# A change to a kernel

A Trainium2 kernel in raw Bass. Each change is traced through the code before it is run; then its result is given, and at the end why.

## The inputs

From the reference program:

~~~python
D_MODEL = 2048
BATCH = 1
SEQ = 256
DEPTH = 2
CTX_LEN = 256
GRID_W = 64
N_EVEN = (DEPTH + 1) // 2
N_ODD = DEPTH // 2
ADA_CHUNKS = 6
NORM_EPS = 1e-6
A_WIDTH = D_MODEL // 2
A_HEAD_DIM = 64
A_HEADS = A_WIDTH // (2 * A_HEAD_DIM)
ROPE_BASE = 10000.0
Q_BLOCK = 128
B_WIDTH = D_MODEL - A_WIDTH
B_HEAD_DIM = 64
B_HEADS = B_WIDTH // B_HEAD_DIM
DECAY_LORA = 64
ICLR_LORA = 64
GATE_LORA = 160
GN_EPS = 64e-5
B_COLS = 3 * B_WIDTH + 2 * DECAY_LORA + 2 * ICLR_LORA + GATE_LORA
IN_COLS = 3 * A_WIDTH + B_COLS
CONV_WIDTH = 31
CONV_CH = D_MODEL
D_FF = 4 * D_MODEL
kernel_name = 'hybrid_diffattn_rwkv7_conformer_dit'
~~~

The reference program's inputs, by name, type and shape:

~~~text
x: float32 [1, 256, 2048]
c: float32 [1, 2048]
ctx: float32 [1, 256, 2048]
c_ctx: float32 [2048]
ada_w: float32 [2, 2048, 12288]
ada_b: float32 [2, 12288]
norm1_g: float32 [2, 2048]
norm2_g: float32 [2, 2048]
mlp_w1: float32 [2, 2048, 8192]
mlp_w2: float32 [2, 8192, 2048]
mix_in_w: float32 [1, 2048, 6560]
mix_out_w: float32 [1, 2048, 2048]
q_norm_g: float32 [1, 64]
k_norm_g: float32 [1, 64]
lambda_q1: float32 [1, 64]
lambda_k1: float32 [1, 64]
lambda_q2: float32 [1, 64]
lambda_k2: float32 [1, 64]
subln_g: float32 [1, 128]
shift_mu: float32 [1, 3488]
decay_w0: float32 [1, 2, 1024]
decay_up: float32 [1, 2, 64, 1024]
iclr_a0: float32 [1, 2, 1024]
iclr_up: float32 [1, 2, 64, 1024]
gate_up: float32 [1, 160, 1024]
k_k: float32 [1, 1024]
k_a: float32 [1, 1024]
r_k: float32 [1, 16, 64]
gn_w: float32 [1, 1024]
gn_b: float32 [1, 1024]
conv_pw1_w: float32 [1, 2048, 4096]
conv_pw1_b: float32 [1, 4096]
conv_dw_w: float32 [1, 31, 2048]
conv_dw_b: float32 [1, 2048]
conv_ln_g: float32 [1, 2048]
conv_ln_b: float32 [1, 2048]
conv_pw2_w: float32 [1, 2048, 2048]
conv_pw2_b: float32 [1, 2048]
~~~

## The kernel

This version passes the check below. Parts that the changes do not touch are left out, as marked.

~~~python
from contextlib import ExitStack
import itertools
import numpy as np
import concourse.bass as bass
from concourse import mybir
ALU = mybir.AluOpType
ACT = mybir.ActivationFunctionType
F32 = mybir.dt.float32
F32R = mybir.dt.float32r
AX_X = mybir.AxisListType.X
P = 128
D = 2048
KT = D // P
SEQ = 256
TOK = 512
# ... lines 16 to 20 left out
HEADS = 8
HD = 64
# ... lines 23 to 28 left out
TAPS = 31
# ... lines 30 to 73 left out
class Steps:
    def __init__(self, eng, sem):
        self.eng, self.sem, self.base, self.n = eng, sem, 0, 0
    def inc(self, ins):
        ins.then_inc(self.sem, 1)
        self.n += 1
    def wait(self):
        self.eng.wait_ge(self.sem, self.base + self.n)
    def link(self, ins):
        self.inc(ins)
        self.wait()
# ... lines 85 to 96 left out
(C_MR, C_MK, C_MV, C_A0, C_A1, C_KK, C_KA, C_RK, C_GW, C_GB) = range(10)
C_HR, C_OR, C_OKA = 10, 13, 16
# ... lines 99 to 109 left out
class Pass:
    def __init__(self, reg, off):
        self.reg, self.off = reg, off
    def n(self, per, c=0):
        return self.reg * per + (self.off * per + c)
    def ds(self, n, first=0):
        return bass.ds(self.reg * n + (self.off * n + first), n)
    def next(self):
        return Pass(self.reg, self.off + 1)
    def last(self):
        return Pass(self.reg, self.off - 1)
# ... lines 121 to 128 left out
        sb("blk", P, P)
        sb("table", P, HEADS, C_N)
        sb("cur", P, C_N)
# ... lines 132 to 144 left out
        sb("t12", P, 2, TOK)
        sb("a", P, 2, TOK)
        sb("kd", P, 2, TOK)
        sb("lw", P, 2, 4, P)
# ... lines 149 to 190 left out
def build_trunk(nc, a, out):
    with ExitStack() as top:
        def sb(stack, name, shape, dt=F32):
            return stack.enter_context(nc.sbuf_tensor(name, shape, dt))
        def sem(name):
            return top.enter_context(nc.semaphore(name))
# ... lines 197 to 199 left out
        ps = top.enter_context(nc.psum_tensor("ps", [P, 8, NB], F32))
# ... lines 201 to 207 left out
        part = line[:, 2:4, :]
# ... lines 209 to 211 left out
        ident = sb(top, "ident_t", [P, P])
# ... lines 213 to 222 left out
        epsc = sb(top, "epsc", [P, 2])
# ... lines 224 to 253 left out
        rw, at = rwkv_memory(nc)
# ... lines 255 to 288 left out
        dve_s, act_s = sem("dve_steps"), sem("act_steps")
# ... lines 290 to 298 left out
        def send(sp, src, n, before, between=None):
# ... lines 300 to 349 left out
        def pe_product(pe, m, groups, before_chunk=None, bank_free=None):
            for c in range(NCH):
# ... lines 352 to 355 left out
                for g, (stationary, wc, x_hi, x_lo, dst, opens) in enumerate(groups):
                    if c == 0 and bank_free:
                        bank_free(g)
                    for kk in range(CHUNK):
                        k = c * CHUNK + kk
                        first, last = k == 0, k == KT - 1
# ... lines 362 to 387 left out
        def pe_transposes(pe, n0, src, tiles):
            per = NB // (tiles * P)
            for i in range(KT // per):
# ... lines 391 to 393 left out
                for j in range(per):
                    for t in range(tiles):
                        k = i * per + j
                        o = (j * tiles + t) * P
                        tr = pe.transpose(ps[:, n % 4, o:o + P], src[:, t, k * P:(k + 1) * P], ident[:, :])
                tr.then_inc(tr_ps, 1)
        def pe_first_turns(pe, k0, k1):
            for k in range(k0, k1):
                if k >= 4:
                    pe.wait_ge(xt_ok, k - 3)
                for t in range(4):
                    tr = pe.transpose(ps[:, k % 4, t * P:(t + 1) * P], xn4[:, t, k * P:(k + 1) * P], ident[:, :])
                tr.then_inc(tr_ps, 1)
# ... lines 407 to 410 left out
        def dve_first_columns(dve, steps, p):
            dve.wait_ge(col_ps, 2 * p + 2)
            for st in range(2):
                for o in (4 * p, 16 + 4 * p):
                    ins = nc.vector.tensor_tensor(mcol[:, 32 * st + o:32 * st + o + 4], ps[:, 6, COLS + 32 * st + o:COLS + 32 * st + o + 4],
# ... lines 416 to 419 left out
            steps.wait()
# ... lines 421 to 424 left out
            steps.wait()
# ... lines 426 to 466 left out
        def act_deviation(act, steps, q):
            squares_at[q] = steps.base + steps.n
            act.wait_ge(norm_sum, q)
            nc.scalar.activation(small[:, 4:6], small[:, 0:2], ACT.Sqrt, scale=1.0 / D, bias=epsc[:, 0:1]).then_inc(norm_std, 1)
# ... lines 471 to 506 left out
        def act_stats(act, q, x, xn, tiles):
# ... lines 508 to 511 left out
            nc.scalar.activation(small[:, 4:4 + tiles], small[:, 0:tiles], ACT.Sqrt, scale=1.0 / D,
                                 bias=epsc[:, 0:1]).then_inc(norm_std, 1)
# ... lines 514 to 532 left out
        def gate_bias(pool, l, c):
            pool.dma_start(gate[:, :], a["ada_b"][l:l + 1, c * D:(c + 1) * D].to_broadcast([P, D])).then_inc(gate_in, 16)
        def gate_part(pool, n, l, c, g):
# ... lines 536 to 538 left out
            pool.dma_start(gate[:, :], mod_d[l, g:g + 1, c * D:(c + 1) * D].to_broadcast([P, D]), accum_op=ALU.add).then_inc(gate_in, 16)
# ... lines 540 to 596 left out
        def piece_step(dve, n):
            b, k = divmod(n, KT)
            acc, scale = macc[b % 3], s32[:, k, 0:1]
            dve.wait_ge(piece_in[n % M_BUF], 16 * (n // M_BUF + 1))
            if k == 0:
                if b >= 3:
                    dve.wait_ge(mrow_ps, b - 2)
                nc.vector.tensor_scalar(acc, piece[n % M_BUF], scale, None, ALU.mult).then_inc(macc_ok, 1)
# ... lines 605 to 650 left out
        def turn_root(act, n):
# ... lines 652 to 654 left out
            nc.scalar.activation(turn_std, turn_ss, ACT.Sqrt, scale=1.0 / HD, bias=epsc[:, 0:1]).then_inc(at_std, 1)
# ... lines 656 to 660 left out
        def turn_rows(dve, steps, n):
# ... lines 662 to 681 left out
            steps.wait()
            steps.link(nc.vector.tensor_tensor(groups, groups, over(cos), ALU.mult))
            nc.vector.tensor_tensor(rows, rows, turn[:, :, :], ALU.add).then_inc(at_rp, 1)
        def turn_tables(dve, steps):
            dve.wait_ge(at_cst, 16 * 9)
            halves = lambda t, h: t.rearrange("p t (x h d) -> p t x h d", h=2, d=HD // 4)[:, :, :, h, :]
            for cos, sin, gain in ((cos_q, sin_q, gain_q), (cos_k, sin_k, gain_k)):
# ... lines 689 to 693 left out
                steps.wait()
        def lambda_sums(dve, steps):
# ... lines 696 to 699 left out
            steps.wait()
# ... lines 701 to 710 left out
        rws = {n: sem("rw_" + n) for n in (
            "cst", "cst2", "lora", "init", "in", "gin", "k", "sq", "nrm_ps", "nrm", "a_ps", "a", "z_ps", "lw",
            "cum_ps", "cum", "v", "prod", "tr_ps", "tr", "sc_ps", "sc", "mb", "mt_d", "mbt_ps", "mt_a", "z_lev", "zz", "off_ps", "off_a", "off_d", "th", "th1",
            "rh_ps", "rh", "u_ps", "u", "o_ps", "o", "st_ps", "sp", "epi_ps", "om", "sqo", "pr",
            "g_ps", "y", "bv", "khd")}
        ZB, MB, GB, NTB = [0, 3], [7, 4], [6, 2], [4, 7]
        NT_DVE = 2 * (LEVELS - 1)
        NS = 2 * LEVELS
        SCB = [7, 2, 6, 0, 1, 3, 4, 7, 2, 6, 1, 3, 4, 7, 2, 6]
        late_half = lambda d: slice((1 - d) * HB, (2 - d) * HB)
        own_half = lambda d: slice(d * HB, (d + 1) * HB)
        def pair_scores(b):
            return rw["scl"] if b else rw["scc"]
        TRB = [3, 6, 0, 1, 3]
# ... lines 725 to 730 stand in the diff
        LAT = [False, False, True, True]
        def bc(x, n):
            return x.rearrange("p d (o t) -> p d o t", o=1).to_broadcast([P, x.shape[1], n, x.shape[2]])
# ... lines 734 to 740 left out
        def rwkv_pool(pool, first):
            R = rw["rkv"]
            def load_inputs(x):
# ... lines 744 to 749 left out
                pool.dma_start(R[:, 0, 1, 1:SEQ + 1], rwkv_d[x.ds(P), SEQ:TOK]).then_inc(rws["in"], 16)
# ... lines 751 to 769 left out
        def act_lora_loads(act):
            for j, r0 in enumerate((WL0, AL0)):
                act.dma_start(lora_in[:, j, :, 1:SEQ + 1], rwkv_d[r0:r0 + P, :].rearrange("p (s t) -> p s t", s=2)).then_inc(rws["lora"], 16)
            act.dma_start(gate_rows[:, 0, 1:SEQ + 1], rwkv_d[GL0:GL0 + P, SEQ:TOK]).then_inc(rws["lora"], 16)
            act.dma_start(gate_rows[0:32, 1, 1:SEQ + 1], rwkv_d[GL0 + P:GL0 + GATE, SEQ:TOK]).then_inc(rws["lora"], 16)
        def act_lora_squash(act):
            W = rws
            act.wait_ge(W["init"], 1)
            nc.scalar.activation(rw["th"][:, 0, :], rw["t12"][:, 0, :], ACT.Tanh).then_inc(W["cst2"], 1)
# ... lines 779 to 781 left out
            nc.scalar.activation(rw["sg"][:, 0, :], rw["t12"][:, 1, 0:SEQ], ACT.Sigmoid).then_inc(W["cst2"], 1)
            nc.scalar.activation(rw["sg"][0:32, 1, :], rw["t12"][0:32, 1, SEQ:TOK], ACT.Sigmoid).then_inc(W["cst2"], 1)
# ... lines 784 to 791 left out
                    src = src.rearrange("p (l d n) -> p l d n", l=LEVELS, d=2)
                act.dma_start(dst, src).then_inc(rws["cst"], 16)
        def rwkv_act(act, steps, attention):
# ... lines 795 to 801 stand in the diff
                    nc.scalar.activation(rw["a"][:, d, :], ps[:, prep_bank(x, d), :], ACT.Sigmoid,
                                         bias=rw["cur"][:, C_A0 + d:C_A0 + d + 1]).then_inc(W["a"], 1)
            def decays(x):
                for d in range(2):
# ... lines 806 to 813 stand in the diff
                    act.wait_ge(W["cum_ps"], x.n(4, n + 1))
                    src = ps[:, prep_bank(x, 5 + n), 0:2 * (P + 1)].rearrange("p (t s) -> p t s", t=2)
                    nc.scalar.activation(rw["ep"][:, d, 2 * pr:2 * pr + 2, :], src, ACT.Exp, scale=-C_DECAY)
                    nc.scalar.activation(rw["en"][:, d, 2 * pr:2 * pr + 2, :], src, ACT.Exp, scale=C_DECAY).then_inc(W["cum"], 1)
            def turned(x):
                for n, dst in enumerate([rw["vt"][:, :, :], rw["kht"][:, 0, :, :], rw["bht"][:, 0, :, :],
                                         rw["kht"][:, 1, :, :], rw["bht"][:, 1, :, :]]):
# ... lines 821 to 831 stand in the diff
                    h = own_half(e)
                    ins = nc.scalar.activation(rw["zz"][h, b, :, :].rearrange("p (i c) s -> p i c s", c=2),
                                               pair_scores(b)[h, :, :, h].rearrange("p c i s -> p i c s"), ACT.Copy)
                ins.then_inc(W["zz"], 1)
            def corners(x, h):
                act.wait_ge(W["off_ps"], x.n(8, h + 1))
                nc.scalar.activation(rw["nt"][:, h, :, :], ps[:, NTB[h], 0:4 * HB].rearrange("p (c s) -> p c s", c=4), ACT.Copy,
                                     scale=-1.0).then_inc(W["off_a"], 1)
# ... lines 840 to 853 left out
            def corner_out(x, b):
                act.wait_ge(W["off_ps"], x.n(8, 6 + 2 * b))
# ... lines 856 to 862 stand in the diff
                    level_values(x, k)
                    if k >= NT_DVE - 2:
# ... lines 865 to 869 left out
            def scan(x, last):
                for c in range(4):
# ... lines 872 to 884 left out
                    elif c == 2:
                        if not last:
                            exponentials(x.next(), (0, 1))
                    else:
                        if not last:
                            exponentials(x.next(), (2, 3))
# ... lines 891 to 899 stand in the diff
                scan(x, last)
            p0 = Pass(0, 0)
            def norm_and_exponentials():
                key_norm(p0)
                exponentials(p0, range(4))
            attention(lambda: rates(p0), lambda: decays(p0), norm_and_exponentials)
# ... lines 906 to 913 left out
        def dve_tables(dve, steps):
            W, V = rws, nc.vector
            R, T, cur = rw["rkv"], rw["table"], rw["cur"]
# ... lines 917 to 921 left out
            steps.wait()
# ... lines 923 to 930 left out
            steps.wait()
# ... lines 932 to 936 left out
            steps.wait()
        def dve_lora(dve, steps, part):
            W, V = rws, nc.vector
            R, T, cur = rw["rkv"], rw["table"], rw["cur"]
# ... lines 941 to 946 left out
            if part == 0:
                dve.wait_ge(W["lora"], 64)
                shift(two(rw["t12"][:, 0, :]), lora_in[:, 0, :, :], two(kd0), cur[:, 0:1], cur[:, 4:5]).then_inc(W["init"], 1)
                dve.wait_ge(W["init"], 1)
            elif part == 1:
                steps.inc(shift(two(rw["al"][:, :]), lora_in[:, 1, :, :], two(kd0), cur[:, 1:2], cur[:, 5:6]))
                steps.wait()
            elif part == 2:
                steps.inc(shift(rw["t12"][:, 1, 0:SEQ], gate_rows[:, 0, :], kd0[:, 0:SEQ], cur[:, 2:3], cur[:, 6:7]))
                steps.wait()
            else:
                shift(rw["t12"][0:32, 1, SEQ:TOK], gate_rows[0:32, 1, :], kd0[0:32, 0:SEQ], cur[0:32, 3:4], cur[0:32, 7:8]).then_inc(W["init"], 1)
# ... lines 959 to 963 left out
        def rwkv_dve(dve, steps, attention):
            W = rws
            V = nc.vector
            R, T, cur = rw["rkv"], rw["table"], rw["cur"]
            two = lambda x: x.rearrange("p (s t) -> p s t", s=2)
            kd0 = rw["kd"][:, 0, :]
            t12 = rw["t12"]
# ... lines 971 to 979 left out
            def shift_half(dst, n):
                steps.wait()
                steps.inc(V.tensor_scalar(dst, dst, cur[:, C_HR + n:C_HR + n + 1], None, ALU.mult))
            def shift_mix(dst, src, tmp, n):
                steps.wait()
# ... lines 985 to 1003 left out
            def shift_value(x, part):
                if part == 0:
                    steps.wait()
                    shift_sum(two(kd1), R[:, 2, :, :])
                elif part == 1:
# ... lines 1009 to 1031 stand in the diff
                dve.wait_ge(W["cum"], x.n(4, 2 * d + 2))
                en = rw["en"][:, d, :, IN[d]:IN[d] + P]
                steps.inc(V.tensor_tensor(rw["kh"][:, d, :, :], four(rw["kd"][:, d, :]), en, ALU.mult))
                steps.wait()
                V.tensor_tensor(rw["bh"][:, d, :, :], four(rw["a"][:, d, :]), en, ALU.mult).then_inc(W["khd"], 1)
            def scaled_queries(x):
                for d in range(2):
                    ep = rw["ep"][:, d, :, :]
                    steps.inc(V.tensor_tensor(rw["kx"][:, d, :, 0, :], four(rw["kk"][:, :]), ep[:, :, EX[d]:EX[d] + P], ALU.mult))
                    if d == 1:
                        steps.wait()
                    ins = V.tensor_tensor(rw["kx"][:, d, 2:4, 1, :], two(rw["r"][:, :]), ep[:, 2:4, IN[d]:IN[d] + P], ALU.mult)
                    if d == 0:
                        steps.inc(ins)
                ins.then_inc(W["prod"], 1)
            def chunk_decays(x):
                for c in range(3):
                    for d in range(2):
                        ins = V.tensor_tensor(rw["pm"][:, d, c, 0:1], rw["ep"][:, d, SCAN[d][c], EN[d]:EN[d] + 1],
                                              rw["en"][:, d, SCAN[d][c + 1], ST[d]:ST[d] + 1], ALU.mult)
                        steps.inc(ins)
            def mask_scores(x, c):
                for inst in range(4):
# ... lines 1055 to 1057 left out
                    if LAT[c]:
                        ins = V.tensor_tensor(rw["scl"][:, c - 2, inst, :].rearrange("p (q t) -> p q t", q=4),
                                              ps[:, SCB[n], :].rearrange("p (q t) -> p q t", q=4), m, ALU.mult)
                    else:
                        ins = V.tensor_tensor(rw["scc"][:, c, inst, :].rearrange("p (q t) -> p q t", q=2),
# ... lines 1063 to 1077 left out
            def own_blocks(x, b):
                dve.wait_ge(W["z_lev"], x.n(NS, NS - 1 + b))
                h = own_half(1)
                V.tensor_copy(rw["tt"][h, 2 * b:2 * b + 2, :, h].rearrange("p c i s -> p i c s"),
                              ps[h, ZB[b], :].rearrange("p (i c s) -> p i c s", c=2, s=HB)).then_inc(W["off_d"], 1)
            def turned_blocks(x, b):
                dve.wait_ge(W["off_ps"], x.n(8, 4 + 3 * b))
                V.tensor_copy(rw["zt"][:, b, :, :], ps[:, MB[b], 0:4 * HB].rearrange("p (j s) -> p j s", s=HB)).then_inc(W["off_d"], 1)
            def corner_out(x, b):
                dve.wait_ge(W["off_ps"], x.n(8, 6 + 2 * b))
# ... lines 1088 to 1103 stand in the diff
            def with_bonus(x):
                steps.wait()
                dve.wait_ge(W["bv"], x.n(1, 1))
                steps.inc(V.tensor_tensor(t12[:, 0, 0:SEQ], t12[:, 0, 0:SEQ], rw["bv"][:, :], ALU.add))
            def gated(x):
                steps.wait()
                dve.wait_ge(W["g_ps"], x.n(1, 2))
                V.tensor_tensor(yT[:, x.ds(1, HEADS), :], t12[:, 0:1, 0:SEQ], ps[:, EPI:EPI + 1, 0:SEQ], ALU.mult).then_inc(W["y"], 1)
            def bonus_sum(x):
                steps.inc(V.tensor_copy(rw["gn"][:, :], cur[:, C_GW:C_GB + 1]))
                steps.inc(V.tensor_tensor(t12[:, 1, 0:SEQ], rw["kd"][:, 0, SEQ:TOK], rw["kd"][:, 1, SEQ:TOK], ALU.add))
            def bonus_product(x):
                steps.wait()
# ... lines 1117 to 1143 stand in the diff
                    elif k == 7:
                        bonus_product(x)
                    elif k == 8:
                        chunk_decays(x)
                    elif k == 9:
# ... lines 1149 to 1167 left out
            def scan(x, last):
                for c in range(4):
                    dve.wait_ge(W["u_ps"], x.n(4, c + 1))
                    V.tensor_tensor(rw["u"][:, :, :], ps[:, 6, 0:4 * HD].rearrange("p (t s) -> p t s", t=4), rw["rh"][:, :, :],
# ... lines 1172 to 1179 stand in the diff
                    if c:
                        steps.link(V.tensor_tensor(new, src, old, ALU.add))
                        src = new
# ... lines 1183 to 1187 left out
                        corner_out(x, 1)
                    if c == 0 and not last:
                        dve.wait_ge(W["bv"], x.n(1, 1))
# ... lines 1191 to 1200 stand in the diff
            def outputs(x):
                dve.wait_ge(W["o_ps"], x.n(2, 2))
                steps.link(V.tensor_tensor(rw["o"][:, P:SEQ], ps[:, 2, 0:P], rw["o"][:, P:SEQ], ALU.add))
                V.tensor_tensor(rw["o"][:, 0:P], ps[:, 2, P:SEQ], rw["o"][:, 0:P], ALU.add).then_inc(W["o"], 1)
            def body(x, first, last):
# ... lines 1206 to 1217 stand in the diff
                    current(p0)
# ... lines 1219 to 1228 stand in the diff
            scaled_keys(p0, 0)
            scaled_keys(p0, 1)
            scaled_queries(p0)
            body(p0, True, False)
            for i in range(1, HEADS - 1):
# ... lines 1234 to 1241 stand in the diff
            gated(p7)
        def rwkv_pe(pe, attention):
            W = rws
            R = rw
            half = lambda h: slice(h * HD, (h + 1) * HD)
            def rates(x, bank_free):
                pe.wait_ge(W["in"], x.n(96, 96))
                bank_free()
                for d in range(2):
                    pe.matmul(ps[:, prep_bank(x, d), :], R["aup"][half(d), :], R["al"][half(d), :], start=True, stop=True).then_inc(W["a_ps"], 1)
            def decays(x, d):
                pe.wait_ge(W["a"], x.n(2, d + 1))
                for t in range(4):
                    mm = pe.matmul(ps[:, prep_bank(x, 2 + d), t * P:(t + 1) * P], R["th"][0:HD + 1, d, t * P:(t + 1) * P], R["wup"][0:HD + 1, d, :],
                                   start=True, stop=True)
# ... lines 1257 to 1264 stand in the diff
                if n == 1:
                    pe.wait_ge(W["nrm"], x.n(1, 1))
                if n >= 2:
                    pe.wait_ge(W["cum"], x.n(4, n - 1))
# ... lines 1269 to 1272 left out
            def turn(x, n):
# ... lines 1274 to 1277 left out
                if n == 4:
                    pe.wait_ge(W["tr"], x.n(5, 1))
                d, src = (n - 1) // 2, R["kh"] if n % 2 else R["bh"]
                for t in range(4):
                    tile = R["v"][:, t * P:(t + 1) * P] if n == 0 else src[:, d, t, :]
                    tr = pe.transpose(ps[:, TRB[n], t * P:(t + 1) * P], tile, ident[:, :])
                tr.then_inc(W["tr_ps"], 1)
            def scores(x, c, first):
                if c == 0:
                    pe.wait_ge(W["prod"], x.n(1, 1))
                    pe.wait_ge(W["tr"], x.n(5, 3))
                if c == 1:
                    pe.wait_ge(W["tr"], x.n(5, 5))
# ... lines 1291 to 1299 left out
            def free_of_scores(x, b):
                pe.wait_ge(W["sc"], x.n(16, max(m for m in range(16) if SCB[m] == b) + 1))
# ... lines 1302 to 1342 left out
            def corner_half(x, b):
                pe.wait_ge(W["zz"], x.n(NS + 2, NS + 1 + b))
                pe.wait_ge(W["off_d"], x.n(6, 1 + b))
# ... lines 1346 to 1363 left out
            def corner(x, b):
                pe.wait_ge(W["off_a"], x.n(6, 3 + b))
                pe.wait_ge(W["off_d"], x.n(6, 3 + 2 * b))
# ... lines 1367 to 1374 left out
            def mean(x):
                pe.wait_ge(W["o"], x.n(2, 2))
# ... lines 1377 to 1383 stand in the diff
                pe.matmul(ps[:, EPI, 0:SEQ], R["gup"][:, 0, :], R["sg"][:, 0, :], start=True, stop=False)
                pe.matmul(ps[:, EPI, 0:SEQ], R["gup"][0:32, 1, :], R["sg"][0:32, 1, :], start=False, stop=True).then_inc(W["g_ps"], 1)
            def bonus(x):
                pe.wait_ge(W["pr"], x.n(1, 1))
                pe.wait_ge(W["y"], x.n(1, 1))
# ... lines 1389 to 1401 stand in the diff
                for k in range(1, NS):
                    if k >= NT_DVE:
                        turn_last(x, k - NT_DVE)
                    if k < NT_DVE:
                        update(x, k)
                    if k in (2, 3):
# ... lines 1408 to 1413 stand in the diff
                update(x, NS - 1)
                corner_half(x, 0)
# ... lines 1416 to 1423 left out
            def outputs_of(c):
# ... lines 1425 to 1432 left out
                mm.then_inc(W["o_ps"], 1)
            def scan(x, last):
# ... lines 1435 to 1437 left out
                for c in range(4):
# ... lines 1439 to 1448 left out
                    if c == 0 and not last:
                        rates(x.next(), bonus_read)
                    elif c == 1:
                        if not last:
                            decays(x.next(), 1)
# ... lines 1454 to 1459 stand in the diff
                    if c % 2 == 0:
                        pe.wait_ge(W["off_a"], x.n(6, 5 + c // 2))
                        pe.wait_ge(W["off_d"], x.n(6, 4 + c))
# ... lines 1463 to 1479 left out
                            pe.wait_ge(W["o"], x.n(2, 1))
                        outputs_of(c)
# ... lines 1482 to 1491 stand in the diff
                if not last:
                    for n in range(5):
                        turn(x.next(), n)
            def body(x, first, last):
                inverse(x, first)
                scan(x, last)
            p0, p7 = Pass(0, 0), Pass(0, HEADS - 1)
            def first_rates():
# ... lines 1500 to 1503 left out
                rates(p0, lambda: pe.wait_ge(at_e, 4 * HEADS))
            def first_decays():
                decays(p0, 0)
                decays(p0, 1)
            def first_norm():
                key_norm(p0)
                decay_sums(p0, 0)
# ... lines 1511 to 1516 stand in the diff
            body(p0, True, False)
            for i in range(1, HEADS - 1):
                body(Pass(0, i), False, False)
            body(p7, False, True)
# ... lines 1521 to 1526 stand in the diff
        M_MLP1 = M_PW2 + 4
        B_OFF = Q_ALL
# ... lines 1529 to 1563 left out
        def late_step(dve, n):
            b, k = divmod(n, KT)
            acc, scale = lacc[:, b % 2, :], cvec[:, 3, k:k + 1]
            dve.wait_ge(late_in[n % L_BUF], 16 * (n // L_BUF + 1))
            if k == 0:
                if b >= 2:
                    dve.wait_ge(mrow_ps, ADA_M + b - 1)
                nc.vector.tensor_scalar(acc, lpiece[n % L_BUF], scale, None, ALU.mult).then_inc(macc_ok, 1)
# ... lines 1572 to 1645 left out
        def act_rest(act, steps):
# ... lines 1647 to 1683 left out
            for n in range(8):
# ... lines 1685 to 1689 left out
                for j in range(4):
                    src = ps[:, 4 + 2 * (n % 2) + j // 2, (j % 2) * SEQ:(j % 2 + 1) * SEQ]
                    bias = col_of("pw1b", (n % 2) * KT + 4 * b + j)
# ... lines 1693 to 1708 left out
            nc.scalar.activation(tmpa[:, 0, 0:SEQ], ps[:, 7, 0:SEQ], ACT.Sqrt, scale=1.0 / D, bias=epsc[:, 0:1]).then_inc(cstd_ok, 1)
# ... lines 1710 to 1723 left out
        def dve_rest(dve, steps):
            V = nc.vector
            stage_end(dve, 3)
            def modulation_columns():
# ... lines 1728 to 1730 left out
                steps.wait()
# ... lines 1732 to 1734 left out
                steps.wait()
# ... lines 1736 to 1809 left out
            def tap(f, t):
# ... lines 1811 to 1813 left out
                else:
                    dve.wait_ge(steps.sem, done[f])
                    ins = V.scalar_tensor_tensor(out=cu[:, f, :], in0=x, scalar=wt, in1=cu[:, f, :], op0=ALU.mult, op1=ALU.add)
                steps.inc(ins)
                done[f] = steps.base + steps.n
            def convolved():
                steps.wait()
# ... lines 1821 to 2066 left out
        def _(act):
# ... lines 2068 to 2114 left out
            A = at
# ... lines 2116 to 2124 left out
            def exponentials(i, ns):
                for n in ns:
# ... lines 2127 to 2129 left out
                    nc.scalar.activation(A["e"][:, n, :], ps[:, SC_BANKS[n], :], ACT.Exp, scale=HD ** -0.5,
                                         bias=A["st"][:, 28 + n:29 + n], accum_out=A["st"][:, 32 + n:33 + n]).then_inc(at_e, 1)
# ... lines 2132 to 2147 left out
            def attention(first_rates, first_decays, first_exponentials):
                keys(0)
                for n in range(HEADS + 1):
                    if n < HEADS:
                        exponentials(n, (0, 1, 2))
                    if n:
                        first_turned(n - 1)
                    if n == HEADS:
                        first_decays()
                    if n < HEADS:
                        exponentials(n, (3,))
                    if n:
                        squares(n - 1)
                    if n + 1 < HEADS:
                        keys(n + 1)
                    if n:
                        root(n - 1)
                    if n == 5:
                        act_lora_squash(act)
                    elif n == 3:
                        act_constant_loads(act)
                    if n == HEADS:
                        first_exponentials()
                    if n < HEADS:
                        act_ada(act, 0, (n + Q_AT) * NB, n + Q_AT, 0, n * 16, 0)
                    if n == HEADS - 1:
                        first_rates()
# ... lines 2175 to 2177 left out
        def _(dve):
# ... lines 2179 to 2238 left out
            A = at
# ... lines 2240 to 2282 left out
            def attention(first_rows, first_keys, first_unit_keys):
                queries(0)
                for n in range(HEADS + 1):
                    if n < HEADS:
                        maxima(n)
                    if n >= 2:
                        rows_out(n - 2)
                    if n:
                        second_turned(n - 1)
                    if n == HEADS:
                        first_keys()
                    if n < HEADS:
                        first_map(n)
                        second_map(n)
                    if n + 1 < HEADS:
                        queries(n + 1)
                    if n:
                        outputs(n - 1)
                    if 1 <= n <= 4:
                        dve_lora(dve, steps, n - 1)
                    elif 5 <= n <= 7:
                        first_rows(n)
                    if n == 6:
                        dve_lora_ones(dve)
                rows_out(HEADS - 1)
                first_unit_keys()
# ... lines 2309 to 2311 left out
        def _(pe):
# ... lines 2313 to 2315 left out
            for q in range(ADA_A):
                for c in range(NCH):
                    pe_ada_chunk(pe, q, q, c, q % 2, q - 1 if q >= 2 else None)
                if q == 1:
# ... lines 2320 to 2325 left out
                    for k in range(KT):
                        tr = pe.transpose(ps[:, 7, k * TAPS:(k + 1) * TAPS], dwr[:, k * P:(k + 1) * P], ident[0:TAPS, 0:TAPS])
# ... lines 2328 to 2359 left out
            A = at
            def turned(i):
# ... lines 2362 to 2371 left out
                for t in range(4):
                    tr = pe.transpose(ps[:, 0, t * P:(t + 1) * P], k[:, t, :], ident[:, :])
                tr.then_inc(at_tp, 1)
                for t in range(2):
                    tr = pe.transpose(ps[:, 1, t * P:(t + 1) * P], q[:, t, :], ident[:, :])
# ... lines 2377 to 2387 left out
            def maps_turned(i):
                for t in range(2):
                    pe.wait_ge(at_p, i * 2 + (t + 1))
                    for k in range(4):
                        tr = pe.transpose(ps[:, k // 2, (k % 2) * SEQ + t * P:(k % 2) * SEQ + (t + 1) * P],
# ... lines 2393 to 2405 left out
            def outputs_turned(i):
                pe.wait_ge(at_on, i + 1)
                for t in range(2):
                    tr = pe.transpose(ps[:, 5, SEQ + t * P:SEQ + (t + 1) * P], A["on"][:, t, :], ident[:, :])
                tr.then_inc(at_ot, 1)
            def attention(first_rates, first_decays, first_norm):
                turned(0)
                for n in range(HEADS + 1):
                    if n < HEADS:
                        scores(n)
                    if n >= 2:
                        outputs_turned(n - 2)
                    if n < HEADS:
                        weights(n, 0)
                        weights(n, 1)
                    if n:
                        maps_turned(n - 1)
                    if n < HEADS:
                        weights(n, 2)
                    if n == HEADS:
                        first_decays()
                    if n:
                        values(n - 1)
                    if n + 1 < HEADS:
                        turned(n + 1)
                    if n < HEADS:
                        weights(n, 3)
                    if n == HEADS - 1:
                        first_rates()
                first_norm()
                outputs_turned(HEADS - 1)
# ... lines 2437 to 2455 left out
~~~

## The check

Each version is built for the chip and then run in the instruction-level simulator with its race detector on. The run must end, and the outputs must be finite and agree with the reference within bounds. A version can fail by a data race, a semaphore race, a deadlock, NaN or inf, wrong values, a read of memory that it has not written, or a refusal by the build. The simulator fills memory that was never written with NaN and refuses most reads of bytes that still belong to an earlier tile. The race detector takes semaphore waits and drains, with what follows from them, as order. Queue order serves between TensorE's matmuls and transposes, except in the row-tile case below; on another engine it does not order a compute instruction's write after an earlier compute instruction's read, whatever the distance. It also counts as data races, when nothing orders them, two engines on one PSUM bank and 32-partition quadrant, reads included; two matmuls from different row tiles of one tiling mode into one bank and quadrant; and two Pool instructions in which different Q7 cores both read or both write the same 16 partitions, the cores being counted from each operand's start partition. A wait on an engine's compute instruction covers its earlier compute instructions. Most reads of SBUF or PSUM bytes last written under another tensor's name are refused, padding included.

## Change 1, to the kernel above

~~~diff
--- before.py
+++ after.py
@@ -725,6 +725,10 @@
         EPI = 5
         PREP = [5, 7, 5, 7, 5, 7, 5, 7, 5]
         FIRST_PREP = [2, 7, 2, 7, 2, 7, 2, 7, 2]
+        def norm_bank(x):
+            return 2 if x.off == 0 else 4
+        def norm_back_bank(x):
+            return 7 if x.off == 0 else 4
         def prep_bank(x, n):
             return (FIRST_PREP if x.off == 0 else PREP)[n]
         RHB = [0, 1]
@@ -795,7 +799,7 @@
             W = rws
             four = lambda b: ps[:, b, :].rearrange("p (t s) -> p t s", t=4)
             def rates(x):
-                act.wait_ge(W["k"], x.n(1, 1))
+                act.wait_ge(W["k"], x.n(2, 1))
                 nc.scalar.activation(rw["t12"][:, 0, :], rw["k"][:, :], ACT.Square, scale=rw["cur"][:, C_KK:C_KK + 1]).then_inc(W["sq"], 1)
                 for d in range(2):
                     act.wait_ge(W["a_ps"], x.n(2, d + 3))
@@ -806,8 +810,8 @@
                     act.wait_ge(W["z_ps"], x.n(2, d + 3))
                     nc.scalar.activation(rw["lw"][:, d, :, :], four(prep_bank(x, 2 + d)), ACT.Sigmoid).then_inc(W["lw"], 1)
             def key_norm(x):
-                act.wait_ge(W["nrm_ps"], x.n(1, 1))
-                nc.scalar.activation(rw["t12"][:, 1, :], ps[:, prep_bank(x, 4), :], ACT.Sqrt).then_inc(W["nrm"], 1)
+                act.wait_ge(W["nrm_ps"], x.n(2, 1))
+                nc.scalar.activation(rw["t12"][:, 1, 0:8], ps[:, norm_bank(x), 0:8], ACT.Sqrt).then_inc(W["nrm"], 1)
             def exponentials(x, ns):
                 for n in ns:
                     d, pr = n // 2, n % 2
@@ -821,11 +825,11 @@
                     act.wait_ge(W["tr_ps"], x.n(5, n + 1))
                     nc.scalar.activation(dst, four(TRB[n]), ACT.Copy, scale=-1.0 if n in (2, 4) else 1.0).then_inc(W["tr"], 1)
             def deviation_squares(x):
-                act.wait_ge(W["om"], x.n(1, 1))
+                act.wait_ge(W["om"], x.n(2, 1))
                 nc.scalar.activation(rw["t12"][:, 0, 0:SEQ], rw["o"][:, :], ACT.Square).then_inc(W["sqo"], 1)
             def deviation(x):
-                act.wait_ge(W["epi_ps"], x.n(3, 3))
-                nc.scalar.activation(rw["t12"][:, 0, SEQ:TOK], ps[:, EPI, SEQ:TOK], ACT.Sqrt, scale=1.0 / HD, bias=epsc[:, 1:2]).then_inc(W["sqo"], 1)
+                act.wait_ge(W["epi_ps"], x.n(4, 3))
+                nc.scalar.activation(rw["t12"][:, 0, SEQ:SEQ + 4], ps[:, EPI, SEQ:SEQ + 4], ACT.Sqrt, scale=1.0 / HD, bias=epsc[:, 1:2]).then_inc(W["sqo"], 1)
             def packed(x, b):
                 act.wait_ge(W["sc"], x.n(16, 8 * b + 8))
                 for e in range(2):
@@ -856,7 +860,6 @@
                 nc.scalar.activation(rw["tt"][own_half(1), 2 * b:2 * b + 2, 2:4, late_half(1)].rearrange("p c i s -> p i c s"),
                                      ps[own_half(1), GB[b], 0:4 * HB].rearrange("p (i c s) -> p i c s", c=2, s=HB), ACT.Copy).then_inc(W["off_a"], 1)
             def inverse(x):
-                packed(x, 1)
                 corners(x, 0)
                 corners(x, 1)
                 for k in range(NT_DVE):
@@ -891,9 +894,10 @@
                 if not last:
                     turned(x.next())
             def body(x, first, last):
+                packed(x, 0)
                 if not first:
                     deviation_squares(x.last())
-                packed(x, 0)
+                packed(x, 1)
                 if not first:
                     deviation(x.last())
                 inverse(x)
@@ -1009,23 +1013,27 @@
                     shift_half(two(kd1), 2)
                 else:
                     shift_mix(two(rw["v"][:, :]), R[:, 2, :, :], two(kd1), 2).then_inc(W["v"], 1)
-            def decayed_keys(x):
-                dve.wait_ge(W["k"], x.n(1, 1))
+            def decayed_keys(x, part):
+                dve.wait_ge(W["k"], x.n(2, 1))
                 dve.wait_ge(W["v"], x.n(1, 2))
                 dve.wait_ge(W["a"], x.n(2, 2))
-                steps.link(V.tensor_scalar(rw["kd"][:, :, :], rw["a"][:, :, :], cur[:, C_KA:C_KA + 1], cur[:, C_OKA:C_OKA + 1], ALU.mult, ALU.add))
+                if part == 0:
+                    steps.inc(V.tensor_scalar(rw["kd"][:, :, :], rw["a"][:, :, :], cur[:, C_KA:C_KA + 1], cur[:, C_OKA:C_OKA + 1], ALU.mult, ALU.add))
+                    return
+                steps.wait()
                 kb = rw["k"][:, :].rearrange("p (o t) -> p o t", o=1).to_broadcast([P, 2, TOK])
                 steps.inc(V.tensor_tensor(rw["kd"][:, :, :], rw["kd"][:, :, :], kb, ALU.mult))
-            def key_scale(x, h):
-                if h == 0:
-                    dve.wait_ge(W["nrm"], x.n(1, 1))
-                    steps.link(V.tensor_scalar(t12[:, 1, :], t12[:, 1, :], 1e-12, None, ALU.max))
-                o = slice(h * SEQ, (h + 1) * SEQ)
-                steps.inc(V.reciprocal(t12[:, 0, o], t12[:, 1, o]))
+            def key_scale(x):
+                dve.wait_ge(W["nrm"], x.n(1, 1))
+                steps.link(V.tensor_scalar(t12[:, 1, 0:8], t12[:, 1, 0:8], 1e-12, None, ALU.max))
+                steps.link(V.reciprocal(t12[:, 1, 8:16], t12[:, 1, 0:8]))
+                V.tensor_copy(t12[:, 0, :].rearrange("p (j s) -> p j s", s=HD),
+                              t12[:, 1, 8:16].rearrange("p (j o) -> p j o", o=1).to_broadcast([P, 8, HD])).then_inc(W["k"], 1)
             def unit_keys(x):
                 steps.wait()
+                dve.wait_ge(W["nrm_ps"], x.n(2, 2))
                 steps.link(V.scalar_tensor_tensor(out=rw["kk"][:, :], in0=rw["k"][:, :], scalar=cur[:, C_KK:C_KK + 1],
-                                                  in1=t12[:, 0, :], op0=ALU.mult, op1=ALU.mult))
+                                                  in1=ps[:, norm_back_bank(x), :], op0=ALU.mult, op1=ALU.mult))
                 kkb = rw["kk"][:, :].rearrange("p (o t) -> p o t", o=1).to_broadcast([P, 2, TOK])
                 steps.link(V.tensor_tensor(rw["a"][:, :, :], rw["a"][:, :, :], kkb, ALU.mult))
             def scaled_keys(x, d):
@@ -1088,16 +1096,19 @@
                 V.tensor_copy(rw["tt"][own_half(0), 2 * b:2 * b + 2, 0:2, late_half(0)].rearrange("p c i s -> p i c s"),
                               ps[own_half(0), GB[b], 0:4 * HB].rearrange("p (i c s) -> p i c s", c=2, s=HB)).then_inc(W["off_d"], 1)
             def centred(x):
-                dve.wait_ge(W["epi_ps"], x.n(3, 2))
+                dve.wait_ge(W["epi_ps"], x.n(4, 2))
                 dve.wait_ge(W["o"], x.n(2, 2))
                 V.scalar_tensor_tensor(out=rw["o"][:, :], in0=ps[:, EPI, 0:SEQ], scalar=-1.0 / HD, in1=rw["o"][:, :],
                                        op0=ALU.mult, op1=ALU.add).then_inc(W["om"], 1)
-            def group_scale(x, h):
+            def group_scale(x):
                 dve.wait_ge(W["sqo"], x.n(2, 2))
-                steps.inc(V.reciprocal(t12[:, 1, h * P:(h + 1) * P], t12[:, 0, SEQ + h * P:SEQ + (h + 1) * P]))
+                steps.link(V.reciprocal(t12[:, 0, SEQ + 4:SEQ + 8], t12[:, 0, SEQ:SEQ + 4]))
+                V.tensor_copy(t12[:, 1, 0:SEQ].rearrange("p (j s) -> p j s", s=HD),
+                              t12[:, 0, SEQ + 4:SEQ + 8].rearrange("p (j o) -> p j o", o=1).to_broadcast([P, 4, HD])).then_inc(W["om"], 1)
             def normalised(x):
                 steps.wait()
-                steps.inc(V.tensor_tensor(t12[:, 0, 0:SEQ], rw["o"][:, :], t12[:, 1, 0:SEQ], ALU.mult))
+                dve.wait_ge(W["epi_ps"], x.n(4, 4))
+                steps.inc(V.tensor_tensor(t12[:, 0, 0:SEQ], rw["o"][:, :], ps[:, EPI, SEQ:TOK], ALU.mult))
             def affine(x):
                 steps.wait()
                 steps.inc(V.tensor_scalar(t12[:, 0, 0:SEQ], t12[:, 0, 0:SEQ], rw["gn"][:, 0:1], rw["gn"][:, 1:2], ALU.mult, ALU.add))
@@ -1117,27 +1128,26 @@
                 V.scalar_tensor_tensor(out=t12[:, 1, 0:SEQ], in0=t12[:, 1, 0:SEQ], scalar=cur[:, C_RK:C_RK + 1],
                                        in1=rw["r"][:, :], op0=ALU.mult, op1=ALU.mult).then_inc(W["pr"], 1)
             def bonus_values(x):
-                dve.wait_ge(W["epi_ps"], x.n(3, 1))
+                dve.wait_ge(W["epi_ps"], x.n(4, 1))
                 V.tensor_tensor(rw["bv"][:, :], ps[:, EPI, SEQ:TOK], rw["v"][:, SEQ:TOK], ALU.mult).then_inc(W["bv"], 1)
             def inverse(x, first, last):
                 for c in range(3):
                     mask_scores(x, c)
-                    if c == 0 and not first:
+                    if c == 1 and not first:
                         centred(x.last())
                 mask_scores(x, 3)
                 for k in range(NS):
                     masked(x, k)
                     if not first:
                         if k == 1:
-                            group_scale(x.last(), 0)
-                            group_scale(x.last(), 1)
-                        elif k == 2:
+                            group_scale(x.last())
+                        elif k == 3:
                             normalised(x.last())
-                        elif k == 3:
+                        elif k == 4:
                             affine(x.last())
-                        elif k == 4:
+                        elif k == 5:
                             with_bonus(x.last())
-                        elif k == 5:
+                        elif k == 6:
                             gated(x.last())
                     if k == 6:
                         bonus_sum(x)
@@ -1172,8 +1182,6 @@
                                     ALU.add).then_inc(W["u"], 1)
                     if c == 3:
                         break
-                    if c == 2 and not last:
-                        key_scale(x.next(), 0)
                     dve.wait_ge(W["st_ps"], x.n(3, c + 1))
                     src = ps[:, 3, 0:2 * HD].rearrange("p (d s) -> p d s", d=2)
                     new, old = sp[:, c % 2, :, :], sp[:, 1 - c % 2, :, :]
@@ -1191,10 +1199,12 @@
                         for part in range(3):
                             shift_value(x.next(), part)
                     if c == 1 and not last:
-                        decayed_keys(x.next())
+                        key_scale(x.next())
+                        decayed_keys(x.next(), 0)
                     if c == 2:
                         if not last:
-                            key_scale(x.next(), 1)
+                            decayed_keys(x.next(), 1)
+                            unit_keys(x.next())
                         dve.wait_ge(W["o_ps"], x.n(2, 1))
                         V.tensor_copy(rw["o"][:, :], ps[:, 2, 0:SEQ]).then_inc(W["o"], 1)
                         dve.wait_ge(W["o"], x.n(2, 1))
@@ -1206,12 +1216,11 @@
                 inverse(x, first, last)
                 scan(x, last)
                 if not last:
-                    unit_keys(x.next())
                     scaled_keys(x.next(), 0)
                     scaled_keys(x.next(), 1)
+                    dve.wait_ge(W["o_ps"], x.n(2, 2))
+                    scaled_queries(x.next())
                 outputs(x)
-                if not last:
-                    scaled_queries(x.next())
             p0, p7 = Pass(0, 0), Pass(0, HEADS - 1)
             def first_rows(n):
                 if n == 5:
@@ -1219,10 +1228,12 @@
                 for part in range(3):
                     (shift_key, shift_query, shift_value)[n - 5](p0, part)
             def first_unit_keys():
-                key_scale(p0, 0)
-                key_scale(p0, 1)
-                unit_keys(p0)
-            attention(first_rows, lambda: decayed_keys(p0), first_unit_keys)
+                key_scale(p0)
+            def first_keys():
+                decayed_keys(p0, 0)
+                decayed_keys(p0, 1)
+            attention(first_rows, first_keys, first_unit_keys)
+            unit_keys(p0)
             stage_end(dve, 2)
             dve.wait_ge(W["cst"], 64)
             steps.link(V.memset(rw["tt"][:, :, :, :], 0.0))
@@ -1234,8 +1245,7 @@
                 body(Pass(0, i), False, False)
             body(p7, False, True)
             centred(p7)
-            group_scale(p7, 0)
-            group_scale(p7, 1)
+            group_scale(p7)
             normalised(p7)
             affine(p7)
             with_bonus(p7)
@@ -1257,8 +1267,20 @@
                 mm.then_inc(W["z_ps"], 1)
             def key_norm(x):
                 pe.wait_ge(W["sq"], x.n(1, 1))
-                pe.wait_ge(W["lw"], x.n(2, 1))
-                pe.matmul(ps[:, prep_bank(x, 4), :], R["blk"][:, :], R["t12"][:, 0, :], start=True, stop=True).then_inc(W["nrm_ps"], 1)
+                if x.off == 0:
+                    pe.wait_ge(W["lw"], x.n(2, 1))
+                else:
+                    pe.wait_ge(W["off_d"], x.last().n(6, 5))
+                for t in range(4):
+                    mm = pe.matmul(ps[:, norm_bank(x), 2 * t:2 * t + 2], R["t12"][:, 0, t * P:(t + 1) * P], R["blk"][:, 0:P:HD], start=True, stop=True)
+                mm.then_inc(W["nrm_ps"], 1)
+            def key_back(x):
+                if x.off == 0:
+                    pe.wait_ge(W["cum"], x.n(4, 3))
+                pe.wait_ge(W["k"], x.n(2, 2))
+                for t in range(4):
+                    tr = pe.transpose(ps[:, norm_back_bank(x), t * P:(t + 1) * P], R["t12"][:, 0, t * P:(t + 1) * P], ident[:, :])
+                tr.then_inc(W["nrm_ps"], 1)
             def decay_sums(x, n):
                 d, pr = n // 2, n % 2
                 pe.wait_ge(W["lw"], x.n(2, 2))
@@ -1377,7 +1399,14 @@
                 pe.matmul(ps[:, EPI, 0:SEQ], R["blk"][:, :], R["o"][:, :], start=True, stop=True).then_inc(W["epi_ps"], 1)
             def variance(x):
                 pe.wait_ge(W["sqo"], x.n(2, 1))
-                pe.matmul(ps[:, EPI, SEQ:TOK], R["blk"][:, :], R["t12"][:, 0, 0:SEQ], start=True, stop=True).then_inc(W["epi_ps"], 1)
+                for t in range(2):
+                    mm = pe.matmul(ps[:, EPI, SEQ + 2 * t:SEQ + 2 * t + 2], R["t12"][:, 0, t * P:(t + 1) * P], R["blk"][:, 0:P:HD], start=True, stop=True)
+                mm.then_inc(W["epi_ps"], 1)
+            def scale_back(x):
+                pe.wait_ge(W["om"], x.n(2, 2))
+                for t in range(2):
+                    tr = pe.transpose(ps[:, EPI, SEQ + t * P:SEQ + (t + 1) * P], R["t12"][:, 1, t * P:(t + 1) * P], ident[:, :])
+                tr.then_inc(W["epi_ps"], 1)
             def gates(x):
                 pe.wait_ge(W["gin"], x.n(32, 32))
                 pe.wait_ge(W["sqo"], x.n(2, 2))
@@ -1389,13 +1418,13 @@
                 pe.matmul(ps[:, EPI, SEQ:TOK], R["blk"][:, :], R["t12"][:, 1, 0:SEQ], start=True, stop=True).then_inc(W["epi_ps"], 1)
             def inverse(x, first):
                 for c in range(4):
-                    if c == 0 and not first:
+                    if c == 2 and not first:
                         mean(x.last())
                     scores(x, c, first)
-                    if c == 2 and not first:
-                        variance(x.last())
                 opened(x, 0)
                 update(x, 0)
+                if not first:
+                    variance(x.last())
                 corners(x, 0)
                 corners(x, 1)
                 opened(x, 1)
@@ -1408,6 +1437,8 @@
                         opened_corner(x, k - 2)
                     if k == 1 and not first:
                         gates(x.last())
+                    elif k == 2 and not first:
+                        scale_back(x.last())
                     elif k == 8:
                         bonus(x)
                 update(x, NS - 2)
@@ -1454,6 +1485,7 @@
                     elif c == 2:
                         if not last:
                             decay_sums(x.next(), 0)
+                            key_back(x.next())
                     elif c == 3 and not last:
                         decay_sums(x.next(), 3)
                     pe.wait_ge(W["rh"], x.n(4, c + 1))
@@ -1482,10 +1514,8 @@
                     if c == 0:
                         corner(x, 1)
                         if not last:
+                            key_norm(x.next())
                             decays(x.next(), 0)
-                    elif c == 1:
-                        if not last:
-                            key_norm(x.next())
                     elif c == 2:
                         if not last:
                             decay_sums(x.next(), 2)
@@ -1511,6 +1541,7 @@
             attention(first_rates, first_decays, first_norm)
             for n in range(1, 4):
                 decay_sums(p0, n)
+            key_back(p0)
             stage_end(pe, 2)
             for n in range(5):
                 turn(p0, n)
@@ -1521,6 +1552,7 @@
             mean(p7)
             variance(p7)
             gates(p7)
+            scale_back(p7)
         M_OUT, M_MLP0 = MIX_M, MIX_M + 4
         M_PW1 = M_MLP0 + 32
         M_PW2 = M_PW1 + 8
~~~

### Trace

1. Hunks in order.
- norm_bank (2 or 4) and norm_back_bank (7 or 4) are new.
- Act: `rates` waits k at 2 per pass. `key_norm` reads 8 columns of norm_bank. om is 2 per pass, epi_ps 4 per pass, and `deviation` reads 4 columns. `packed(x, 1)` moves ahead of `deviation`.
- DVE: `decayed_keys` is split. `key_scale` works on 8 columns of t12 and increments k. `unit_keys` reads PSUM. `group_scale` increments om, and `normalised` reads EPI's upper half. The epilogue steps move one to two slots.
- DVE scan: `key_scale` goes to c 1 and `unit_keys` to c 2. `scaled_queries` now precedes `outputs`.
- First pass: `unit_keys(p0)` follows attention.
- PE: `key_norm` is four 2-column matmuls. `key_back` and `scale_back` are new transposes. `mean` moves from before scores 0 to before scores 2, and `variance` moves after `update(x, 0)`. `key_norm` goes to c 0.

2. Is the new layout right? `R["t12"][:, 0, t * P:(t + 1) * P]` is stationary and `R["blk"][:, 0:P:HD]` supplies columns 0 and 64, so the output is [128 tokens, 2]. Column 2t+h holds head h of token tile t. The copy to `"p (j s) -> p j s", s=HD` puts it at t*128 + h*64 + s, and transposing tile t returns [channel, token]. `group_scale` does the same with 4 groups over 256 columns. The layout holds if blk is a 0/1 head mask; its fill is left out.

3. Are the operands legal? `unit_keys` takes in0 from SBUF and in1 from PSUM, and `normalised` likewise. The Trainium skill's PSUM page allows one PSUM tensor input per VectorE instruction. Every transpose output is fp32, 512 or 256 columns, inside one bank. The four matmuls with start=True in one bank clear bits but not data, and nothing accumulates there.

4. Do the counts agree? k per pass: `shift_key` then `key_scale`, so 2x+1 and 2x+2. The waits are `x.n(2, 1)` in `rates` and `decayed_keys`, and `x.n(2, 2)` in `key_back`. nrm_ps: `key_norm` 1, `key_back` 2. om: `centred` 1, `group_scale` 2. epi_ps: bonus of x is 1; mean, variance and scale_back are 2, 3, 4. For pass 3: 13, 14, 15, 16. Each semaphore has one incrementing engine, so no mix of increments can meet a wait early.

5. Is bank 4 free for `key_norm(x.next())`? It waits `pe.wait_ge(W["off_d"], x.last().n(6, 5))`. DVE's off_d order by its off_ps thresholds is own 0, own 1, turned 0 (4), corner 0 (6), turned 1 (7), corner 1 (8). The fifth is `turned_blocks(x, 1)`, the reader of MB[1]=4. Act's read of NTB[0]=4 is covered by `corner`'s off_a wait. `key_back` waits k=2, which follows nrm, hence Act's read of bank 4. The next PE writer is score n=6, behind prod, which follows `unit_keys`. Bank 4 is ordered.

6. First pass: `key_norm` uses bank 2 after lw 1. `decay_sums(p0, 1)` reuses bank 2 after nrm. `key_back` uses bank 7 after `W["cum"], x.n(4, 3)`, that is after Act read decay sum 2 from bank 7. DVE runs `key_scale(p0)` inside attention and `unit_keys(p0)` after it; PE reaches `key_back` before `stage_end(pe, 2)`. No cycle appears.

7. Can the moved waits deadlock the scan? PE `key_norm` at c 0 needs sq, produced by Act's `rates` from k; the following `decays(x.next(), 0)` already needs `a`, which Act makes after that same Square. DVE c 1 waits nrm; PE has issued the matmuls by then. Act's own place for `key_norm` is in lines left out. PE c 2 `key_back` needs k from DVE c 1, and DVE c 2 needs nrm_ps from that. This is acyclic in the printed lines.

8. t12 reuse: Act's `deviation_squares` overwrites t12[:,0] after om, which follows DVE's nrm_ps 2 wait, hence `key_back`'s read. `group_scale` overwrites t12[:,1,0:256] after `key_scale`'s copy read columns 8:16; the chain k, `key_back`, nrm_ps, `unit_keys` orders it. `bonus_sum` at k 6 overwrites t12[:,1] after `normalised` waited epi_ps 4, hence after `scale_back`'s read. These close.

9. EPI bank 5: `gates` waits sqo 2, so Act's and DVE's earlier reads are finished. `scale_back` comes after `gates` on PE, and `normalised` waits epi_ps 4, covering both writes. `gated` runs at k 6 and `bonus` at k 8 waits y. Ordered. `mean` waits o 2, which follows `scaled_keys` and its cum 4 wait, so decay sum 3 in bank 5 has been read.

10. `scaled_queries` before `outputs`: is kx free? The added `dve.wait_ge(W["o_ps"], x.n(2, 2))` puts PE's output matmuls before the write. That half is closed.

11. What else did the old order protect? `outputs` reads `ps[:, 2, 0:P]` and `ps[:, 2, P:SEQ]`, then increments o. The old code ran these reads before `ins.then_inc(W["prod"], 1)`, and PE's `mean`, with `pe.wait_ge(W["o"], x.n(2, 2))`, stood before scores 0. Two covers existed.

12. Now take the end of pass 0. DVE: `scaled_queries(p1)` raises prod to 2, then `outputs(p0)` begins its linked add from bank 2, then the second add. PE after its turns enters `inverse(p1)`, and at c=0 there is no `mean`. The waits shown are `W["prod"], x.n(1, 1)` = 2 and `W["tr"], x.n(5, 3)` = 8. tr is Act's count and says nothing of `outputs`. Scores 0 to 3 go to SCB[0..3] = 7, 2, 6, 0, as `mask_scores` reads `ps[:, SCB[n], :]`. So score 1 writes bank 2 while DVE may still be reading bank 2. `mean`, with its o wait, now comes only at c=2.

13. Does another printed wait close it? `turn` targets banks 3, 6, 0, 1, 3, and Act's `packed` is later. No printed increment after the `outputs` reads reaches PE before score 1. Lines 1291 to 1299 of `scores` are left out and the diff does not touch them; a wait on o there would close this, but none is shown. The same happens at every pass from 1 to 7. The Trainium skill's PSUM page counts a TensorE write against a VectorE read on one bank and quadrant as a collision, and the overwrite would also spoil o.

14. Weighing: layout, counts, t12, bank 4 and EPI hold. The single open fault is bank 2, where DVE's `outputs` reads and PE's second score write are unordered after prod was raised early and `mean` was moved. The forecast is a data race reported first, with the left-out lines of `scores` as the remaining doubt.

Verdict before the run: it fails with a data race (chance of passing: 35 in 100).

### Result

The version failed with a data race.

~~~text
PsumBankConflict: PSUM bank conflict (core 0): PE WRITE(ps) and the earlier DVE READ(ps) both use PSUM bank 2, partitions 0-31, and nothing orders them: the earlier instruction is DVE instruction #811 and engine PE is only synchronized with DVE instructions through #810.
Prior Instruction I-7458 : DVE TensorTensor wait:S[rw_o_ps]>=2 out=[dt.float32@rw_o_set+128:[[256, 128], [1, 128]]] in=[dt.float32@ps_set+1024:[[4096, 128], [1, 128]], dt.float32@rw_o_set+128:[[256, 128], [1, 128]]] op=AluOpType.add  update:S[dve_steps]++1
Current Instruction I-15645 :  PE Matmult out=[dt.float32@ps_set+1024:[[4096, 128], [1, 128]]] in=[dt.float32@rw_kx_set+131072:[[2048, 64], [1, 128]], dt.float32@rw_bh_set+65536:[[1024, 64], [1, 128]]] start_tensor_calc=True stop_tensor_calc=True tile_size=(64, 128) tile_position=(64, 0) 
~~~

## Trying a fix

Step 12 found this fault. DVE #811 is the first linked add of `outputs`, reading bank 2 at offset 1024; the PE matmul is a score writing that bank, ordered only through #810. PE needs `W["o"]` complete before scores 0, keeping `mean` late.

~~~diff
--- before.py
+++ after.py
@@ -1419,4 +1419,6 @@
             def inverse(x, first):
                 for c in range(4):
+                    if c == 0 and not first:
+                        pe.wait_ge(W["o"], x.last().n(2, 2))
                     if c == 2 and not first:
                         mean(x.last())
~~~

The count `x.last().n(2, 2)` is reached only by the second add of `outputs`, so both bank 2 reads precede every score of the next pass. No cycle follows: `outputs` itself waits only on `W["o_ps"]`, which PE raises earlier, and the DVE steps ahead of it (`unit_keys`, `scaled_keys`) rest on PE's `key_back` and `decay_sums`, which PE also issues before this wait. The remaining risk is a second fault in the moved epilogue from pass 1 on, which the run had not yet reached; steps 8 and 9 cover its main reuses, so passing is likely. Chance of passing: 85 in 100.

The patched version passed the check.

The run confirms that the wait on `W["o"]` orders the bank 2 accesses and that no second fault follows in the simulator; the patched version was not run on a chip. The wait cures the race but also holds score 0, which uses bank 7, so its overlap with `outputs` is given up. Putting `outputs` back before `scaled_queries` would order them too, giving up the early prod. Under the patch the early prod releases no score either, because score 0 now also waits for `outputs`, which follows `scaled_queries` on DVE.

## Why change 1 failed

The deciding rule, in the check and in the Trainium skill's PSUM page, is that TensorE and VectorE accesses to one bank and quadrant need an order. That page reports errors and wrong data, so a chip can be harmed too. In the starting kernel `outputs` preceded the prod increment and `mean` preceded score 0, so either covered the reads.

The trace in hindsight. The forecast was right. Steps 11 to 13 decided it.

Step 1 is false in "The epilogue steps move one to two slots": `normalised`, `affine`, `with_bonus` and `gated` each move one slot (2 to 3, 3 to 4, 4 to 5, 5 to 6), `centred` moves one (c 0 to c 1), and `group_scale` stays at k 1.

Step 13's doubt about the left-out lines of `scores` is settled: no wait there covers the add. Steps 2 (fill of blk), 4 (increment in `shift_key`) and 7 (Act's place for `key_norm`) rested partly on unprinted lines. The patched version, which keeps those parts, passes in the simulator.

To carry over. When a semaphore-raising instruction is moved ahead of PSUM accesses on its engine, or a wait on another engine that covered such accesses is moved later, list every bank and quadrant those accesses use and check that the other engine's next access to each is still ordered after them.
